# A change to a kernel

A Trainium2 kernel in raw Bass. Each change is traced through the code before it is run; then its result is given, and at the end why.

## The inputs

From the reference program:

~~~python
D_MODEL = 1024
BATCH = 1
SEQ = 1024
DEPTH = 1
BLOCK = 128
HEAD_DIM = 64
A_HEADS = 4
A_QK = 32
A_V = 2 * A_QK
B_QHEADS = 4
B_KVHEADS = 2
B_WINDOW = 128
C_PATTERNS = ((128, 1), (512, 4), (2048, 16))
C_HEADS = 4
D_HEADS = 4
D_TOPK_MAX = 256
IDX_HEADS = 8
IDX_DIM = 32
REL_BUCKETS = 32
REL_MAX_DIST = 2048
A_BIAS0 = 0
B_BIAS0 = A_BIAS0 + A_HEADS
C_BIAS0 = B_BIAS0 + B_QHEADS
D_BIAS0 = C_BIAS0 + len(C_PATTERNS) * C_HEADS
N_BIAS_HEADS = D_BIAS0 + D_HEADS
N_BRANCH = 4
BRANCH_WIDTH = 256
N_EXPERTS = 16
N_GROUPS = 4
EXPERTS_PER_GROUP = N_EXPERTS // N_GROUPS
TOP_K = 2
GROUP_SCORE_TOPK = 2
D_FF_EXPERT = 256
MOE_BLOCK = 128
DEEPNORM_ALPHA = (2 * DEPTH) ** 0.25
DEEPNORM_BETA = (8 * DEPTH) ** -0.25
IN_WIDTH = sum(w for _, w in IN_SPLITS)
kernel_name = 'hybrid_gated_four_mixer_deepnorm_moe'
_drawn_inputs = setup_inputs
def setup_inputs(seed: int = 0) -> dict:
    key = jax.random.key(seed)
    ks = jax.random.split(key, 21)
    L, D, E, F = DEPTH, D_MODEL, N_EXPERTS, D_FF_EXPERT
    def nrm(k, shape, s):
        return jax.random.normal(k, shape, jnp.float32) * s
    return {
        'x': nrm(ks[0], (BATCH, SEQ, D), 1.0),
        'c': nrm(ks[1], (BATCH, D), 1.0),
        'rel_table': nrm(ks[2], (REL_BUCKETS, N_BIAS_HEADS), 0.5),
        'w_router': nrm(ks[3], (D, E), D ** -0.5),
        'b_router': nrm(ks[4], (E,), 0.01),
        'w_ada': nrm(ks[5], (L, D, 6 * D), 0.1 * D ** -0.5),
        'b_ada': nrm(ks[6], (L, 6 * D), 0.01),
        'w_in': nrm(ks[7], (L, D, IN_WIDTH), D ** -0.5),
        'a_lambda_q': nrm(ks[8], (L, 2, A_QK), 0.1),
        'a_lambda_k': nrm(ks[9], (L, 2, A_QK), 0.1),
        'a_subln_g': 1.0 + nrm(ks[10], (L, A_V), 0.01),
        'b_sinks': nrm(ks[11], (L, B_QHEADS), 0.5),
        'w_branch': nrm(ks[12], (L, N_BRANCH, BRANCH_WIDTH, D), BRANCH_WIDTH ** -0.5),
        'w_out': nrm(ks[13], (L, D, D), DEEPNORM_BETA * D ** -0.5),
        'ln1_g': 1.0 + nrm(ks[14], (L, D), 0.01),
        'ln1_b': nrm(ks[15], (L, D), 0.01),
        'w_exp_gate': nrm(ks[16], (L, E, D, F), D ** -0.5),
        'w_exp_up': nrm(ks[17], (L, E, D, F), D ** -0.5),
        'w_exp_down': nrm(ks[18], (L, E, F, D), DEEPNORM_BETA * F ** -0.5),
        'ln2_g': 1.0 + nrm(ks[19], (L, D), 0.01),
        'ln2_b': nrm(ks[20], (L, D), 0.01),
    }
def setup_inputs(seed=0):
    import zlib
    import numpy as np
    out = dict(_drawn_inputs(seed))
    spreads = {}
    factors = {'a_subln_g': 7.229, 'b_sinks': 23.08, 'ln2_g': 32.247, 'ln2_b': 33.487}
    for name, (base, spread) in spreads.items():
        noise = np.random.default_rng([zlib.crc32(name.encode()), seed]).standard_normal(out[name].shape)
        drawn = base * np.exp(spread * noise) if base else spread * noise
        out[name] = __import__('jax').numpy.asarray(drawn.astype(out[name].dtype))
    for name, factor in factors.items():
        out[name] = (out[name] * factor).astype(out[name].dtype)
    return out
~~~

## The kernel

This version passes the check below. Parts that the changes do not touch are left out, as marked.

~~~python
import math
from contextlib import ExitStack
import numpy as np
import concourse.bass as bass
from concourse import mybir
F32 = mybir.dt.float32
ALU = mybir.AluOpType
ACT = mybir.ActivationFunctionType
AX = mybir.AxisListType
P = 128
D = 1024
S = 1024
KT = D // P
NT = S // P
HALF = 512
HD = 64
NE = 16
FF = 256
NB = 2 * S // P + NE - 1
ALPHA = 2.0 ** 0.25
EPS = 1e-5
LAM0 = 0.8 - 0.6 * math.exp(0.0)
TOPK = 256
MASKED = -1.0e30
TAKEN = -3.0e38
LOWEST = -3.4e38
SPLITS = (("a_q", 256), ("a_k", 256), ("a_v", 256), ("b_q", 256), ("b_k", 128), ("b_v", 128),
          ("c_q", 768), ("c_k", 768), ("c_v", 768), ("d_q", 256), ("d_k", 64), ("d_v", 64),
          ("i_q", 256), ("i_k", 32), ("i_w", 8), ("gate", 4096))
COL = {}
for _n, _w in SPLITS:
    COL[_n] = sum(w for _, w in SPLITS[:len(COL)])
IN_WIDTH = sum(w for _, w in SPLITS)
TABLES = (("A", 0, 1024, 1023, 1, 1023), ("B", 4, 256, 255, 1, 127), ("C0", 8, 256, 255, 1, 128),
          ("C1", 12, 256, 255, 4, 128), ("C2", 16, 128, 127, 8, 127), ("D", 20, 1024, 1023, 1, 1023))
TAB_OFF, _o = {}, 0
for _t in TABLES:
    TAB_OFF[_t[0]] = _o
    _o += _t[2] + P
TAB_W = _o
def table_constants():
    onehot = np.zeros((32, TAB_W), np.float32)
    mask = np.zeros((4, TAB_W), np.float32)
    for name, _, width, d0, dil, most in TABLES:
# ... lines 45 to 60 left out
    return dict(before=(p[:, None] < p[None, :]).astype(np.float32), ones=np.ones((P, P), np.float32),
                iota_row=np.broadcast_to(p, (P, P)).copy(),
                token_id=(p[:, None] + P * np.arange(NT, dtype=np.float32)[None, :]), onehot=onehot, tabmask=mask, headsel=sel.reshape(4, 256), blockones=blockones,
                ident=np.eye(P, dtype=np.float32), causal=tri, iota=iota)
N_TAB = sum(-(-(x[2] + P) // HALF) for x in TABLES)
def build(nc, t, out, scratch):
    ctx = ExitStack()
    with ctx:
        def sb(name, shape, dt=F32):
            return ctx.enter_context(nc.sbuf_tensor(name, shape, dt))
        def sem(name):
            return ctx.enter_context(nc.semaphore(name))
        KB = 256
        uT_ = sb("uT", [P, KT, S])
        oT_ = sb("oT", [P, 4, 2, S])
        ring_ = sb("ring", [P, 2, KT * HALF])
        qkv_ = sb("qkv", [P, 32 * KB])
        strips_ = sb("strips", [P, 30 * KB])
        SR = sb("SR", [P, 4, S])
        PT = sb("PT", [P, 2, S])
# ... lines 81 to 86 left out
        badaT = sb("badaT", [P, 48])
        modT = sb("modT", [P, 48])
        cT = sb("cT", [P, 2, KT])
        lamq = sb("lamq", [32, 2, 2])
# ... lines 91 to 112 left out
        ring = [ring_[:, i, :].rearrange("p (k n) -> p k n", k=KT) for i in range(2)]
        qT = qkv_[:, 0:2 * S].rearrange("p (a s) -> p a s", a=2)
        kT = qkv_[:, 2 * S:4 * S].rearrange("p (a s) -> p a s", a=2)
        V = qkv_[:, 4 * S:6 * S].rearrange("p (t n) -> p t n", t=NT)
# ... lines 117 to 129 left out
        pb = [ctx.enter_context(nc.psum_tensor(f"pb{i}", [P, HALF], F32)) for i in range(2)]
        psS = [ctx.enter_context(nc.psum_tensor(f"psS{i}", [P, S], F32)) for i in range(2)]
        psT = ctx.enter_context(nc.psum_tensor("psT", [P, S], F32))
        XG, XT, YB = (qkv_[:, 2 * i * S:2 * (i + 1) * S].rearrange("p (r s) -> p r s", r=2) for i in range(3))
        SIG, HN, HT = (qkv_[:, 6 * S + i * HALF:6 * S + (i + 1) * HALF].rearrange("p (r s) -> p r s", r=2) for i in range(3))
        before, ones, iota_row = (SR[:, 3, i * P:(i + 1) * P] for i in range(3))
# ... lines 136 to 139 left out
        small = strips_[:, 6 * S + 11 * P:6 * S + 12 * P]
        pair = [(psT[:, 0:HALF], psT[:, HALF:S]), (pb[0][:], pb[1][:])]
        const_in = sem("const_in")
        x_in = sem("x_in")
        piece_step, piece_summed = sem("piece_step"), sem("piece_summed")
        vecs_in, vecs_T, c_ready = sem("vecs_in"), sem("vecs_T"), sem("c_ready")
        w_landed = [sem("w_landed0"), sem("w_landed1")]
        ada_used = sem("ada_used")
        ada_summed = sem("ada_summed")
        w_used = sem("w_used")
        cond_ready = sem("cond_ready")
        lam_ops = sem("lam_ops")
        lam_sum = sem("lam_sum")
        lam_exp = sem("lam_exp")
        mod_sum = sem("mod_sum")
        mod_ready = sem("mod_ready")
        out_ready, out_taken = sem("out_ready"), sem("out_taken")
        tab_ready, tab_taken, tab_out = sem("tab_ready"), sem("tab_taken"), sem("tab_out")
        stripD_in = sem("stripD_in")
        ada_in = [sem("ada_in0"), sem("ada_in1")]
        shifted_out = sem("shifted_out")
        strip_in, stripAD_in = sem("strip_in"), sem("stripAD_in")
        scores_ready, scores_taken = sem("scores_ready"), sem("scores_taken")
# ... lines 163 to 200 left out
        silu_ready, pool_step, gather_go = sem("silu_ready"), sem("pool_step"), sem("gather_go")
        phase = sem("phase")
        dve_step, act_step = sem("dve_step"), sem("act_step")
        w = t["w_in"][0]
        def ada(c):
            return [(t["w_ada"][0], HALF * c, HALF, 0)]
        chunks = [ada(c) for c in range(4)]
        chunks.append([(w, COL["i_q"], 256, 0)] + [(w, COL["i_k"], 32, 256 + 32 * r) for r in range(4)]
                      + [(w, COL["i_w"], 8, 384)])
        PROJ = {}
        WITH_ADA = ("C0", "C1", "C2", "A")
        def branch_chunks(name, q, k, v):
            PROJ[name] = len(chunks)
            chunks.append([(w, q, 256, 0)] + k)
            chunks.append([v])
        bk, dk = COL["b_k"], COL["d_k"]
        branch_chunks("B", COL["b_q"], [(w, bk, 64, 256), (w, bk, 64, 320), (w, bk + 64, 64, 384),
# ... lines 218 to 223 left out
        ORDER = ("B", "C0", "C1", "C2", "A", "D")
        VCOLS = {"A": 256, "B": 128, "C0": 256, "C1": 256, "C2": 256, "D": 64}
        KCOLS = {"A": 2, "B": 2, "C0": 2, "C1": 2, "C2": 2, "D": 1}
        BASE = {"B": 0, "C0": 32, "C1": 64, "C2": 96, "A": 128, "D": 192}
        N_IDX = 8 * (NT - 2)
        def units(name):
            for j in range(NT):
                for h in range(4):
                    if name in "AD":
                        yield h, j, 0, j + 1
                    elif name == "C1":
                        yield h, j, j - j % 2, j + 1
                    elif name == "C2":
                        yield h, j, j, j + 1
                    else:
                        yield h, j, max(0, j - 1), j + 1
        def pt_banks(k0, k1):
            return -(-(k1 - k0) // 4)
# ... lines 242 to 247 left out
        def bias_strip(name, h, n):
            if name in "AD":
                return stripAD[:, h, S - n:S]
            if name == "B":
                return stripB[:, h, 256 - n:256]
            g = int(name[1])
            return stripC[g][:, h, 256 - n:256] if g < 2 else stripC[g][:, h, 0:P]
        def idx_tile(j):
            at = sum((i + 1) * P for i in range(2, j))
            return isel[:, at:at + (j + 1) * P]
        def tile_tokens(ap, name, j):
            if name == "C1":
                return ap.rearrange("p (a r) -> p r a", r=4)[:, j // 2, (j % 2) * P:(j % 2) * P + P]
            if name == "C2":
                return ap.rearrange("p (a r) -> p r a", r=8)[:, j, :]
            return ap[:, j * P:(j + 1) * P]
        def half_in_order(dst, src, name, hf):
            if name in ("C1", "C2"):
                r = 4 if name == "C1" else 8
                n = HALF // r
                return (dst.rearrange("p (r a) -> p r a", r=r)[:, :, hf * n:(hf + 1) * n],
                        src.rearrange("p (a r) -> p r a", r=r))
            return dst[:, hf * HALF:(hf + 1) * HALF], src
        def rows_to_tokens(dst, src, name, hf):
            if name in ("C1", "C2"):
                r = 4 if name == "C1" else 8
                return (dst.rearrange("p (a r) -> p r a", r=r)[:, hf * r // 2:(hf + 1) * r // 2, :],
                        src.rearrange("p (r a) -> p r a", r=r // 2))
            return dst[:, hf * HALF:(hf + 1) * HALF], src
        RAW = {"A": 0, "B": 1, "C0": 2, "C1": 0, "C2": 3, "D": 3}
        def stand(eng, n):
            eng.drain().then_inc(phase, 1)
            eng.wait_ge(phase, 5 * n)
# ... lines 281 to 283 left out
        picked = strips_[:, 6 * S + 7 * P:6 * S + 8 * P]
        earlier = PT[:, 1, 0:(NT + 1) * NE]
        topw, rank, blk, moved = (PT[:, 1, 2 * P + 2 * NT * i:2 * P + 2 * NT * (i + 1)] for i in range(4))
        blk_sum = PT[:, 1, 3 * P:3 * P + NB]
        blk_new = PT[:, 1, 3 * P + 32:3 * P + 32 + NB]
        blk_tmp = PT[:, 1, 3 * P + 64:3 * P + 64 + NB]
        blk_cmp = PT[:, 1, HALF:HALF + NB * NE].rearrange("p (b e) -> p b e", e=NE)
        ada_acc = oT_[:, 0, :, :].rearrange("p a s -> p (a s)")
        ada_w = [PT[:, i, :].rearrange("p (k n) -> p k n", n=P) for i in range(2)]
        onehot = SR[0:32, :, :].rearrange("p r s -> p (r s)")[:, 0:TAB_W]
        relt = PT[0:32, 0, 0:24]
        bcols = SR[:, 0:2, :].rearrange("p r (c n) -> p (r c n)", n=64)
        fac = [SR[0:4, g, :] for g in range(3)]
        fmax = SR[0:4, 3, :]
        fden = [PT[0:4, 0, :], PT[0:4, 1, :], bm[0:4, 0, :]]
        N_CONST = 12
        vecs = PT[0:56, 1, HALF:HALF + P]
        down_all = isel[:, 0:4 * S].rearrange("p (r n) -> p r n", r=2)
        def refill(b):
            return not isinstance(b, int) or b >= 2
        def blocks(eng, step_of):
            step_of(0, 0, 0)
            step_of(1, 1, 1)
            step_of(2, 0, 2)
            step_of(3, 1, 3)
            with eng.Fori(2, NB // 2) as i:
                step_of(i * 2, 0, 2)
                step_of(i * 2 + 1, 1, 3)
            step_of(NB - 1, 0, NB - 1)
        OUTS = {"A": 16 + 6 + NT + 32 + 5 * (8 + NT + 32)}
        ADA_AT = {name: 16 + 6 + NT + 8 * i + (i + 1) * (8 + NT + 32) for i, name in enumerate(WITH_ADA)}
        def strip(eng, dst, name, h, s):
            width = {x[0]: x[2] for x in TABLES}[name]
            c0 = TAB_OFF[name] + P - 1
            src = scratch["shifted"][h, 0:P * (TAB_W + P)].rearrange("(p n) -> p n", p=P)[:, c0:c0 + width]
            eng.dma_start(dst, src).then_inc(s, 16)
        block = ctx.enter_context(nc.Block())
        @block.sync
        def _(sp):
            def chunk(n):
                if 2 <= n < 6:
                    sp.wait_ge(ada_used, n - 1)
                elif n >= 6:
                    sp.wait_ge(w_used, n - 5)
                for src, c0, wd, at in chunks[n]:
                    sp.dma_start(ring[n % 2][:, :, at:at + wd],
                                 src[:, c0:c0 + wd].rearrange("(k p) n -> p k n", p=P)).then_inc(w_landed[n % 2], 16)
            chunk(0)
            chunk(1)
            for n in range(2, 5):
                chunk(n)
            sp.wait_ge(tab_taken, N_TAB)
            sp.dma_start(scratch["gtab"], isel[0:4, 0:TAB_W]).then_inc(tab_out, 16)
            sp.wait_ge(tab_out, 16)
            for h in range(4):
                sp.dma_start(scratch["shifted"][h, 0:P * (TAB_W + P + 1)].rearrange("(p n) -> p n", p=P)[:, 0:TAB_W],
                             scratch["gtab"][h:h + 1, :].broadcast_to([P, TAB_W])).then_inc(shifted_out, 16)
            chunk(5)
            sp.wait_ge(shifted_out, 64)
            for h in range(4):
                strip(sp, stripB[:, h, :], "B", h, strip_in)
                for g in range(3):
                    strip(sp, stripC[g][:, h, :], f"C{g}", h, strip_in)
                strip(sp, stripAD[:, h, :], "A", h, stripAD_in)
            for n in range(6, PROJ["C0"] + 2):
                chunk(n)
            for i, name in enumerate(WITH_ADA):
                for m in range(8):
                    sp.wait_ge(out_ready, ADA_AT[name] + max(0, 2 * m - 2))
                    if name == "A" and m == 0:
                        sp.wait_ge(norm_taken, 4 + 24)
                    c0 = 2 * D + (8 * i + m) * P
                    sp.dma_start(ada_w[m % 2], t["w_ada"][0][:, c0:c0 + P].rearrange("(k p) n -> p k n", p=P)
                                 ).then_inc(ada_in[m % 2], 16)
                for n in range(PROJ[name] + 2, PROJ[name] + 4):
                    chunk(n)
            stand(sp, 1)
            sp.wait_ge(gcols_out, 32)
            for r, src in enumerate((scratch["gates"][0:1, :], t["ln1_g"], t["ln1_b"],
                                     scratch["gates"][1:2, :], t["ln2_g"], t["ln2_b"])):
                sp.dma_start(rows[:, r, :], src.broadcast_to([P, D])).then_inc(rows_in, 16)
            for d in range(KT):
                if d >= 2:
# ... lines 367 to 417 left out
        def _(pe):
# ... lines 419 to 425 left out
            last_pt = {0: 0, 1: 0}
            def landed(n):
                pe.wait_ge(w_landed[n % 2], 16 * sum(len(chunks[i]) for i in range(n % 2, n + 1, 2)))
            def bank():
                if n_out >= 2:
                    pe.wait_ge(out_taken, n_out - 1)
                return pb[n_out % 2]
            def norm_bank():
                if n_norm >= 2:
                    pe.wait_ge(norm_taken, n_norm - 1)
                return psT[:, (n_norm % 2) * HALF:(n_norm % 2 + 1) * HALF]
            pe.wait_ge(vecs_in, 48)
            nc.tensor.transpose(psT[:, 0:56], vecs, ident[0:56, 0:56]).then_inc(vecs_T, 1)
            pe.wait_ge(const_in, 16 * N_CONST)
            n = 0
            for name, h0, width, *_ in TABLES:
                for c in range(0, width + P, HALF):
                    wd = min(HALF, width + P - c)
                    if n >= 2:
                        pe.wait_ge(tab_taken, n - 1)
                    at = TAB_OFF[name] + c
                    mm(psS[n % 2][0:4, 0:wd], PT[0:32, 0, h0:h0 + 4], onehot[:, at:at + wd],
                       start=True, stop=True).then_inc(tab_ready, 1)
                    n += 1
            pe.wait_ge(lam_ops, 1)
            mm(psT[:, HALF:HALF + 2], PT[0:32, 1, 0:P], PT[0:32, 1, P:P + 2], start=True, stop=True).then_inc(lam_sum, 1)
            for m in range(2 * KT):
                if m % 4 == 0:
                    pe.wait_ge(ada_summed, m // 4 + 1)
                last = mm(psT[:, m:m + 1], ada_acc[:, m * P:(m + 1) * P], ones_col[:], start=True, stop=True)
            last.then_inc(mod_sum, 1)
            pe.wait_ge(x_in, 16 * NT)
            for k in range(KT):
                for hf in range(2):
                    o = bank()
                    for q in range(4):
                        last = nc.tensor.transpose(o[:, q * P:(q + 1) * P], xn[:, 4 * hf + q, k * P:(k + 1) * P], ident[:])
                    last.then_inc(out_ready, 1)
                    n_out += 1
            pe.wait_ge(out_taken, n_out)
            def project_T(n, cols, with_ada=False):
                nonlocal n_out, n_ada
                for c in range(cols):
                    for hf in range(2):
                        o = bank()
                        for k in range(KT):
                            last = mm(o[:], ring[n % 2][:, k, c * P:(c + 1) * P], uT[:, k, hf * HALF:(hf + 1) * HALF],
                                      start=(k == 0), stop=(k == KT - 1))
                        last.then_inc(out_ready, 1)
                        n_out += 1
                        if with_ada:
                            i = n_ada % 2
                            pe.wait_ge(piece_summed, n_ada + 1)
                            mm(bank()[:, 0:1], ada_w[i][:, 0, :], ones_col[:], start=True, stop=True).then_inc(out_ready, 1)
                            n_out += 1
                            n_ada += 1
            def project_V(n, name, cols, at=0):
                nonlocal n_out
                for j in range(NT):
                    o = bank()
                    for k in range(KT):
                        last = mm(o[:, 0:cols], tile_tokens(uT[:, k, :], name, j), ring[n % 2][:, k, at:at + cols],
                                  start=(k == 0), stop=(k == KT - 1))
                    last.then_inc(out_ready, 1)
                    n_out += 1
            landed(4)
            project_T(4, 3)
            project_V(4, "I", 8, 384)
            pe.drain().then_inc(w_used, 1)
            pe.wait_ge(out_taken, n_out)
            for j in range(2, NT):
                for h in range(8):
                    if s >= 2:
                        pe.wait_ge(relu_taken, s - 1)
                    r = 32 * (h % 4)
                    for c in range(0, (j + 1) * P, HALF):
                        wd = min(HALF, (j + 1) * P - c)
                        last = mm(psS[s % 2][:, c:c + wd], qT[r:r + 32, h // 4, j * P:(j + 1) * P],
                                  ikT[r:r + 32, c:c + wd], start=True, stop=True)
                    last.then_inc(scores_ready, 1)
                    s += 1
            pe.wait_ge(relu_taken, s)
            for name in ORDER:
                n = PROJ[name]
                landed(n)
                project_T(n, 2 + KCOLS[name], name in WITH_ADA)
                pe.drain().then_inc(w_used, 1)
                landed(n + 1)
                project_V(n + 1, name, VCOLS[name])
                pe.drain().then_inc(w_used, 1)
                pe.wait_ge(out_taken, n_out)
                todo = list(units(name))
# ... lines 518 to 551 left out
                def weigh_values(i):
                    nonlocal n_out
                    h, j, k0, k1 = todo[i]
                    u = ORDER.index(name) * 32 + i
                    pe.wait_ge(pT_copied, BANKS[BASE[name] + (2 * i if name == "A" else i)])
                    o = bank()
                    vh = {"B": h // 2, "D": 0}.get(name, h)
                    for q in range(k0, k1):
                        last = mm(o[0:64, 0:P], V[:, q, vh * HD:(vh + 1) * HD],
                                  PT[:, u % 2, (q - k0) * P:(q - k0 + 1) * P], start=(q == k0), stop=(q == k1 - 1))
                    last.then_inc(out_ready, 1)
                    n_out += 1
# ... lines 564 to 582 left out
                if name == "C2":
# ... lines 584 to 593 left out
                    for g in range(3):
                        for pr in range(2):
                            for hf in range(2):
                                mm(norm_bank(), hsel[:, pr, :], fac[g][:, hf * HALF:(hf + 1) * HALF],
                                   start=True, stop=True).then_inc(norm_ready, 1)
                                n_norm += 1
                if name == "A":
                    for i in range(4):
                        pe.wait_ge(sq_ready, i + 1)
                        mm(norm_bank(), bones[:], bm[:, i % 2, 0:HALF], start=True, stop=True).then_inc(norm_ready, 1)
                        n_norm += 1
                if n_norm:
# ... lines 606 to 629 left out
            def to_vT(j):
                nonlocal n_out
                pe.wait_ge(x1_ready, j + 1)
                for hf in range(2):
                    o = bank()
                    for q in range(4):
                        k = 4 * hf + q
                        last = nc.tensor.transpose(o[:, q * P:(q + 1) * P], x1[:, j, k * P:(k + 1) * P], ident[:])
                    last.then_inc(out_ready, 1)
                    n_out += 1
# ... lines 640 to 662 left out
            mm(pb[0][:, 0:P], ones, earlier[:, 0:P], start=False, stop=True)
            mm(pb[0][:, P:P + NE], ones, earlier[:, P:P + NE], start=True, stop=True).then_inc(ranks, 1)
            pe.wait_ge(hots_ready, 1)
            for c in range(2 * NT):
# ... lines 667 to 670 left out
            def rows_T(b, r, least):
                pe.wait_ge(xg_in[r], (b // 2 + 1) * 16 if isinstance(b, int) else b * 8 + (16 - 8 * r))
                if refill(b + 1):
                    pe.wait_ge(xt_taken, b)
                for k in range(KT):
                    last = nc.tensor.transpose(psT[:, k * P:(k + 1) * P], XG[:, r, k * P:(k + 1) * P], ident[:])
                last.then_inc(xt_ready, 1)
            def pe_slot(b):
                return bass.ds(pe.value_load(block_slot[0:1, bass.ds(b, 1)], min_val=0, max_val=1), 1)
            def gate_up(b, r, slot):
                pe.wait_ge(e_in[r], (b // 2 + 1) * 48 if isinstance(b, int) else b * 24 + (48 - 24 * r))
                pe.wait_ge(xt_taken, b + 1)
                if refill(b):
                    pe.wait_ge(ht_taken, b - 1)
                for k in range(KT):
                    last = mm(pb[r][:], XT[:, r, k * P:(k + 1) * P], ring_[:, slot, k * HALF:(k + 1) * HALF],
                              start=(k == 0), stop=(k == KT - 1))
                last.then_inc(gu_ready, 1)
            def hidden_T(b, r):
                pe.wait_ge(h_ready, b + 1)
                for f in range(2):
                    last = nc.tensor.transpose(pb[r][:, f * P:(f + 1) * P], HN[:, r, f * P:(f + 1) * P], ident[:])
                last.then_inc(ht_ready, 1)
            def down(b, r, slot):
                pe.wait_ge(ht_taken, b + 1)
                if refill(b):
                    pe.wait_ge(yb_ready, b - 1)
                for c in range(2):
                    for f in range(2):
                        last = mm(psS[r][:, c * HALF:(c + 1) * HALF], HT[:, r, f * P:(f + 1) * P],
                                  down_all[:, slot, f * S + c * HALF:f * S + (c + 1) * HALF], start=(f == 0), stop=(f == 1))
                last.then_inc(down_ready, 1)
            def pe_block(b, r, least):
                slot = pe_slot(b)
                slot_before = pe_slot(b - 1) if least >= 1 else None
                if least < NB - 1:
                    rows_T(b + 1, 1 - r, least + 1)
                gate_up(b, r, slot)
                if least >= 1:
                    down(b - 1, 1 - r, slot_before)
                hidden_T(b, r)
# ... lines 712 to 715 left out
        def _(act):
            fn = nc.scalar.activation
            n_out = n_self = n_pt = n_vT = 0
            def take(dst, src, scale=1.0, bias=None):
                nonlocal n_out
                act.wait_ge(out_ready, n_out + 1)
                if bias is None:
                    ins = fn(dst, src, ACT.Copy, scale=scale)
                else:
                    ins = fn(dst, src, ACT.Identity, scale=scale, bias=bias)
                ins.then_inc(out_taken, 1)
                n_out += 1
            def nxt():
                return pb[n_out % 2]
# ... lines 730 to 732 left out
            for a, b in ((lamq[:, 0, :], t["a_lambda_q"][0].rearrange("m d -> d m")),
# ... lines 734 to 739 left out
                         (sink[:], t["b_sinks"][0:1, :].broadcast_to([P, 4]))):
                act.dma_start(a, b, allow_slow_non_contiguous=True).then_inc(const_in, 16)
            for j in range(NT):
                act.dma_start(xn[:, j, :], t["x"][0, j * P:(j + 1) * P, :]).then_inc(x_in, 16)
            act.wait_ge(c_ready, 1)
            fn(cT[:, 1, :], cT[:, 0, :], ACT.Exp, scale=-1.0).then_inc(act_step, 1)
            act.wait_ge(mod_ready, 1)
            for k in range(KT):
                for hf in range(2):
                    take(uT[:, k, hf * HALF:(hf + 1) * HALF], nxt()[:], scale=modT[:, 8 + k:9 + k], bias=modT[:, k:k + 1])
            act.wait_ge(lam_sum, 1)
            fn(lam[:, 0:2], psT[:, HALF:HALF + 2], ACT.Exp).then_inc(lam_exp, 1)
            for c in range(3):
                for hf in range(2):
# ... lines 754 to 758 left out
            for j in range(2, NT):
                for h in range(8):
                    act.wait_ge(scores_ready, s + 1)
                    if s >= 4:
                        act.wait_ge(relu_used, s - 3)
                    fn(SR[:, s % 4, 0:(j + 1) * P], psS[s % 2][:, 0:(j + 1) * P], ACT.Relu).then_inc(relu_taken, 1)
                    s += 1
            for name in ORDER:
# ... lines 767 to 777 left out
                def exps(i):
                    h, j, k0, k1 = todo[i]
                    n = (k1 - k0) * P
                    for m in range(2 if name == "A" else 1):
                        a = BASE[name] + (2 * i + m if name == "A" else i)
                        act.wait_ge(biased, a + 1)
                        fn(SR[:, a % 4, 0:n], SR[:, a % 4, 0:n], ACT.Exp, bias=negm[:, a:a + 1],
                           accum_out=den[:, a:a + 1]).then_inc(probs_ready, 1)
                def copy_probs(i):
# ... lines 787 to 793 left out
                    for b, c in enumerate(range(k0, k1, 4)):
                        wd = (min(c + 4, k1) - c) * P
                        act.wait_ge(pT_ready, n_pt + 1)
                        fn(PT[:, u % 2, b * HALF:b * HALF + wd], psT[:, b * HALF:b * HALF + wd], ACT.Copy).then_inc(pT_copied, 1)
                        n_pt += 1
                def take_output(i):
                    h, j, k0, k1 = todo[i]
                    dst = tile_tokens(oT[:, RAW[name], h // 2, :], name, j)
                    take(dst[(h % 2) * 64:(h % 2) * 64 + 64], nxt()[0:64, 0:P])
# ... lines 803 to 817 left out
                if name == "A":
                    for i in range(4):
                        act.wait_ge(ms_ready, i + 1)
                        fn(bm[:, i % 2, 0:HALF], bm[:, i % 2, 0:HALF], ACT.Sqrt, bias=epsc[:]).then_inc(rms_ready, 1)
            act.wait_ge(mod_ready, 2)
            for r, c0 in ((0, 16), (1, 40)):
                act.dma_start(scratch["gates"][r].rearrange("(k p) -> p k", p=P), modT[:, c0:c0 + 8],
                              allow_slow_non_contiguous=True).then_inc(gcols_out, 16)
            stand(act, 1)
            for n in range(4 * KT):
                act.wait_ge(gate_ready, n + 1)
                if n >= 4:
                    act.wait_ge(proj_taken, n - 3)
                fn(SR[:, n % 4, :], psS[n % 2][:], ACT.Sigmoid).then_inc(sig_ready, 1)
            stand(act, 2)
            def take_vT(j):
                nonlocal n_out
                for hf in range(2):
                    act.wait_ge(out_ready, n_out + 1)
                    for q in range(4):
                        k = 4 * hf + q
                        ins = fn(vT[:, k, j * P:(j + 1) * P], pb[n_out % 2][:, q * P:(q + 1) * P], ACT.Identity,
                                 scale=modT[:, 32 + k:33 + k], bias=modT[:, 24 + k:25 + k])
                    ins.then_inc(out_taken, 1)
                    n_out += 1
# ... lines 843 to 852 left out
            def take_rows(b, r, least):
                act.wait_ge(xt_ready, b + 1)
                if refill(b):
                    act.wait_ge(gu_ready, b - 1)
                for k in range(KT):
                    ins = fn(XT[:, r, k * P:(k + 1) * P], psT[:, k * P:(k + 1) * P], ACT.Identity,
                             scale=modT[:, 32 + k:33 + k], bias=modT[:, 24 + k:25 + k])
                ins.then_inc(xt_taken, 1)
            def store_results(b, r):
                act.wait_ge(yb_ready, b + 1)
                act.dma_start(scratch["yb"][bass.ds(b * P, P), :] if not isinstance(b, int) else
                              scratch["yb"][b * P:(b + 1) * P, :], YB[:, r, :]).then_inc(yb_out[r], 16)
# ... lines 865 to 884 left out
        def _(pool):
            pool.wait_ge(cond_ready, 1)
            for m in range(32):
                piece = ada_w[m % 2]
                pool.wait_ge(ada_in[m % 2], 16 * (m // 2 + 1))
                nc.gpsimd.tensor_tensor(piece, piece, cT[:, 1, :].unsqueeze(2).broadcast_to([P, KT, P]), ALU.mult
                                        ).then_inc(piece_step, 1)
                for i, n in enumerate((4, 2, 1)):
                    pool.wait_ge(piece_step, 3 * m + i + 1)
                    nc.gpsimd.tensor_tensor(piece[:, 0:n, :], piece[:, 0:n, :], piece[:, n:2 * n, :], ALU.add
                                            ).then_inc(piece_step if n > 1 else piece_summed, 1)
            pool.wait_ge(a_biased, 1)
            for h in range(4):
                strip(pool, stripAD[:, h, :], "D", h, stripD_in)
            pool.wait_ge(stripD_in, 64)
            n = 0
            for j in range(2, NT):
                pool.wait_ge(sel_ready, j - 1)
                for h in range(4):
                    if n >= 2:
                        pool.wait_ge(biased, BASE["D"] + 8 + n - 1)
                    elif n == 0:
                        pool.wait_ge(norm_taken, 4 + 24 + 4)
                        pool.wait_ge(sum_done, 2)
                    wd = (j + 1) * P
                    nc.gpsimd.tensor_tensor(bm[:, n % 2, 0:wd], stripAD[:, h, S - wd:S], idx_tile(j), ALU.add
                                            ).then_inc(bm_ready, 1)
                    n += 1
            stand(pool, 1)
            stand(pool, 2)
            stand(pool, 3)
            pool.wait_ge(x1_out, 16 * NT)
            pool.wait_ge(slots_ready, 1)
            def gather_rows(b, r, least):
                if refill(b):
                    pool.wait_ge(xt_ready, b - 1)
                idx = slot_idx[:, b:b + 1] if isinstance(b, int) else slot_idx[:, bass.ds(b, 1)]
                nc.gpsimd.tensor_copy(slot_now[:, r:r + 1], idx).then_inc(pool_step, 1)
                pool.wait_ge(pool_step, b + 1)
                pool.sem_inc(gather_go, 1)
                nc.gpsimd.indirect_dma_start(XG[:, r, :], None, scratch["x1"],
                                             bass.IndirectOffsetOnAxis(ap=slot_now[:, r:r + 1], axis=0)
                                             ).then_inc(xg_in[r], 16)
            blocks(pool, gather_rows)
            pool.wait_ge(yb_out[0], 16 * (NB // 2 + 1))
            pool.wait_ge(yb_out[1], 16 * (NB // 2))
            for c in range(2 * NT):
                j, m = c // 2, c % 2
                if c >= 4:
                    pool.wait_ge(y_added, c // 2 - 1)
                nc.gpsimd.indirect_dma_start(picks[:, c % 4, :], None, scratch["yb"],
                                             bass.IndirectOffsetOnAxis(ap=dest_idx[:, 8 * m + j:8 * m + j + 1], axis=0)
                                             ).then_inc(pick_in[c % 4], 16)
        @block.vector
        def _(dve):
            v = nc.vector
            n_self = 0
            def step(ins):
                nonlocal n_self
                n_self += 1
                ins.then_inc(dve_step, 1)
                dve.wait_ge(dve_step, n_self)
            v.memset(epsc[:], EPS)
            v.memset(ones_col[:], 1.0)
            dve.wait_ge(vecs_T, 1)
            v.tensor_copy(badaT[:], psT[:, 0:48])
            v.tensor_copy(cT[:, 0, :], psT[:, 48:56]).then_inc(c_ready, 1)
            dve.wait_ge(act_step, 1)
            step(v.tensor_scalar(cT[:, 1, :], cT[:, 1, :], 1.0, None, ALU.add))
            step(v.reciprocal(cT[:, 1, :], cT[:, 1, :]))
            v.tensor_tensor(cT[:, 1, :], cT[:, 1, :], cT[:, 0, :], ALU.mult).then_inc(cond_ready, 1)
            dve.wait_ge(cond_ready, 1)
            for n in range(4):
                acc = ada_acc[:, n * HALF:(n + 1) * HALF]
                dve.wait_ge(w_landed[n % 2], 16 * (n // 2 + 1))
                step(v.tensor_scalar(acc, ring[n % 2][:, 0, :], cT[:, 1, 0:1], None, ALU.mult))
                for k in range(1, KT):
                    step(v.scalar_tensor_tensor(acc, ring[n % 2][:, k, :], cT[:, 1, k:k + 1], acc, ALU.mult, ALU.add))
                dve.sem_inc(ada_used, 1)
                dve.sem_inc(ada_summed, 1)
            dve.wait_ge(const_in, 16 * N_CONST)
            v.memset(PT[0:32, 1, 0:P], 1.0)
            v.tensor_tensor(PT[0:32, 1, P:P + 2], lamq[:, 0, :], lamq[:, 1, :], ALU.mult).then_inc(lam_ops, 1)
            n = 0
            for name, h0, width, *_ in TABLES:
                for c in range(0, width + P, HALF):
                    wd = min(HALF, width + P - c)
                    at = TAB_OFF[name] + c
                    dve.wait_ge(tab_ready, n + 1)
                    v.tensor_tensor(isel[0:4, at:at + wd], psS[n % 2][0:4, 0:wd], isel[0:4, at:at + wd], ALU.add
                                    ).then_inc(tab_taken, 1)
                    n += 1
            dve.wait_ge(mod_sum, 1)
            step(v.tensor_tensor(modT[:, 0:16], psT[:, 0:16], badaT[:, 0:16], ALU.add))
            v.tensor_scalar(modT[:, 8:16], modT[:, 8:16], 1.0, None, ALU.add).then_inc(mod_ready, 1)
            dve.wait_ge(lam_exp, 1)
            step(v.tensor_tensor(lam[:, 2:3], lam[:, 1:2], lam[:, 0:1], ALU.subtract))
            step(v.tensor_scalar(lam[:, 3:4], lam[:, 2:3], -LAM0, None, ALU.add))
            step(v.tensor_scalar(subg[:], subg[:], 1.0 - LAM0, None, ALU.mult))
            dve.wait_ge(tab_out, 16)
            s = 0
            for j in range(2, NT):
                acc = idx_tile(j)
                wd = (j + 1) * P
                for h in range(8):
                    dve.wait_ge(relu_taken, s + 1)
                    if h == 0:
                        ins = v.tensor_scalar(acc, SR[:, s % 4, 0:wd], iw[:, j, 0:1], None, ALU.mult)
                    else:
                        ins = v.scalar_tensor_tensor(acc, SR[:, s % 4, 0:wd], iw[:, j, h:h + 1], acc, ALU.mult, ALU.add)
                    ins.then_inc(relu_used, 1)
                    s += 1
                    dve.wait_ge(relu_used, s)
                step(v.tensor_tensor(acc[:, j * P:], acc[:, j * P:], causal[:], ALU.add))
            def top_k(j, r0=0, r1=TOPK // 8):
                acc = idx_tile(j)
                for _ in range(r0, r1):
                    step(v.max(top8[:], acc))
                    step(v.match_replace(acc, top8[:], acc, TAKEN))
                if r1 == TOPK // 8:
                    v.tensor_scalar(acc, acc, TAKEN, MASKED, ALU.not_equal, ALU.mult).then_inc(sel_ready, 1)
            n_norm = n_diff = 0
            def norm_src():
                nonlocal n_norm
                dve.wait_ge(norm_ready, n_norm + 1)
                n_norm += 1
                return psT[:, ((n_norm - 1) % 2) * HALF:((n_norm - 1) % 2 + 1) * HALF]
            TOPS = {"B": ((2,), (3, 0, 16)), "C0": ((3, 16), (4,)), "C1": ((5,),), "C2": ((6,),), "A": ((7,),), "D": ()}
            for name in ORDER:
# ... lines 1014 to 1019 left out
                if name == "D":
                    step(v.tensor_tensor(modT[:, 16:48], modT[:, 16:48], badaT[:, 16:48], ALU.add))
                    for c0 in (16, 32):
                        step(v.tensor_scalar(modT[:, c0:c0 + 8], modT[:, c0:c0 + 8], 1.0, None, ALU.add))
                    v.tensor_scalar(modT[:, 40:48], modT[:, 40:48], 1.0, None, ALU.add).then_inc(mod_ready, 1)
                    dve.wait_ge(stripD_in, 64)
                for i, (h, j, k0, k1) in enumerate(units(name)):
                    wd = (k1 - k0) * P
                    maps = 2 if name == "A" else 1
                    for m in range(maps):
# ... lines 1030 to 1042 left out
                        dve.wait_ge(scores_taken, a + 1)
                        v.tensor_scalar(negm[:, a:a + 1], mx[:, a:a + 1], -1.0, None, ALU.mult).then_inc(biased, 1)
                    if name == "A":
                        if i == 31:
# ... lines 1047 to 1073 left out
                if name == "C2":
                    for g in range(3):
                        for st in (fac[g], fden[g]):
                            for hf in range(2):
                                dst, src = rows_to_tokens(st, norm_src()[0:4, :], f"C{g}", hf)
                                v.tensor_copy(dst, src).then_inc(norm_taken, 1)
                    dve.wait_ge(norm_taken, n_norm)
                    step(v.tensor_tensor(fmax, fac[0], fac[1], ALU.max))
# ... lines 1082 to 1133 left out
            def layer_norm(dst, tmp, r, n):
                for hf in range(2):
                    ins = v.bn_stats(stats[:, 0, hf, :], tmp[:, hf * HALF:(hf + 1) * HALF])
                    step(ins)
                step(v.bn_aggr(mv[:, 0, :], stats[:, 0, :, :].rearrange("p a b -> p (a b)")))
                dve.sem_inc(var_ready, 1)
                dve.wait_ge(sd_ready, n + 1)
                step(v.reciprocal(sd[:, 1:2], sd[:, 0:1]))
                step(v.tensor_scalar(dst, tmp, mv[:, 0, 0:1], sd[:, 1:2], ALU.subtract, ALU.mult))
                step(v.tensor_tensor(dst, dst, rows[:, r, :], ALU.mult))
                return v.tensor_tensor(dst, dst, rows[:, r + 1, :], ALU.add)
            dve.wait_ge(rows_in, 96)
            tmp = SR[:, 2, :]
            for j in range(NT):
                dve.wait_ge(y_ready, j + 1)
                v.tensor_tensor(tmp, psS[j % 2][:], rows[:, 0, :], ALU.mult).then_inc(y_taken, 1)
                dve.wait_ge(y_taken, j + 1)
                dve.wait_ge(xr_in[j % 2], 16 * (j // 2 + 1))
# ... lines 1152 to 1157 left out
            R = [route[:, i] for i in range(11)]
# ... lines 1159 to 1177 left out
            def first_best(mask, vals, n, tmp_):
                iot = iota[:, 0:n].unsqueeze(1).broadcast_to([P, NT, n])
                spread = c1.unsqueeze(2).broadcast_to([P, NT, n])
                step(v.tensor_reduce(c1, vals, AX.X, ALU.max))
                step(v.tensor_tensor(tmp_, vals, spread, ALU.is_equal))
                step(v.tensor_tensor(tmp_, tmp_, iot, ALU.mult))
                step(v.tensor_reduce(c1, tmp_, AX.X, ALU.min))
                step(v.tensor_tensor(mask, iot, spread, ALU.is_equal))
# ... lines 1186 to 1256 left out
            def results(b, r, least):
                dve.wait_ge(down_ready, b + 1)
                if refill(b):
                    dve.wait_ge(yb_out[r], b // 2 * 16 if isinstance(b, int) else b * 8 - 8 * r)
                v.tensor_copy(YB[:, r, :], psS[r][:]).then_inc(yb_ready, 1)
            def dve_block(b, r, least):
                dve.wait_ge(gsig_ready, b + 1)
                v.tensor_tensor(SIG[:, r, :], pb[r][:, 0:FF], SIG[:, r, :], ALU.mult).then_inc(silu_ready, 1)
                dve.wait_ge(silu_ready, b + 1)
                if refill(b):
                    dve.wait_ge(ht_ready, b - 1)
                v.tensor_tensor(HN[:, r, :], pb[r][:, FF:2 * FF], SIG[:, r, :], ALU.mult).then_inc(h_ready, 1)
                if least >= 1:
                    results(b - 1, 1 - r, least - 1)
# ... lines 1271 to 1285 left out
_INS = ['x', 'c', 'rel_table', 'w_router', 'b_router', 'w_ada', 'b_ada', 'w_in', 'a_lambda_q', 'a_lambda_k',
        'a_subln_g', 'b_sinks', 'w_branch', 'w_out', 'ln1_g', 'ln1_b', 'w_exp_gate', 'w_exp_up', 'w_exp_down',
        'ln2_g', 'ln2_b']
def kernel(**inputs):
# ... lines 1290 to 1294 left out
    t = {name: nc.dram_tensor(f"in_{name}", a.shape, mybir.dt.from_np(a.dtype), kind="ExternalInput").ap()
         for name, a in arrays.items()}
    out = nc.dram_tensor("out", (1, S, D), F32, kind="ExternalOutput").ap()
    scratch = {"gtab": nc.dram_tensor("gtab", (4, TAB_W), F32, kind="Internal").ap(),
               "shifted": nc.dram_tensor("shifted", (4, P * (TAB_W + P + 1)), F32, kind="Internal").ap(),
               "x1": nc.dram_tensor("x1_rows", (S, D), F32, kind="Internal").ap(),
               "yb": nc.dram_tensor("block_results", (NB * P, D), F32, kind="Internal").ap(),
               "gates": nc.dram_tensor("gate_rows", (2, D), F32, kind="Internal").ap()}
# ... lines 1303 to 1306 left out
~~~

## The check

Each version is built for the chip and then run in the instruction-level simulator with its race detector on. The run must end, and the outputs must be finite and agree with the reference within bounds. A version can fail by a data race, a semaphore race, a deadlock, NaN or inf, wrong values, a read of memory that it has not written, or a refusal by the build. The simulator fills memory that was never written with NaN and refuses most reads of bytes that still belong to an earlier tile.

## Change 1, to the kernel above

~~~diff
--- before.py
+++ after.py
@@ -1,5 +1,6 @@
 import math
 from contextlib import ExitStack
+from itertools import islice
 import numpy as np
 import concourse.bass as bass
 from concourse import mybir
@@ -144,6 +145,7 @@
         piece_step, piece_summed = sem("piece_step"), sem("piece_summed")
         vecs_in, vecs_T, c_ready = sem("vecs_in"), sem("vecs_T"), sem("c_ready")
         w_landed = [sem("w_landed0"), sem("w_landed1")]
+        ada_uT_in = [sem("ada_uT_in0"), sem("ada_uT_in1")]
         ada_used = sem("ada_used")
         ada_summed = sem("ada_summed")
         w_used = sem("w_used")
@@ -204,7 +206,7 @@
         w = t["w_in"][0]
         def ada(c):
             return [(t["w_ada"][0], HALF * c, HALF, 0)]
-        chunks = [ada(c) for c in range(4)]
+        chunks = [ada(0), ada(1)]
         chunks.append([(w, COL["i_q"], 256, 0)] + [(w, COL["i_k"], 32, 256 + 32 * r) for r in range(4)]
                       + [(w, COL["i_w"], 8, 384)])
         PROJ = {}
@@ -288,6 +290,7 @@
         blk_new = PT[:, 1, 3 * P + 32:3 * P + 32 + NB]
         blk_tmp = PT[:, 1, 3 * P + 64:3 * P + 64 + NB]
         blk_cmp = PT[:, 1, HALF:HALF + NB * NE].rearrange("p (b e) -> p b e", e=NE)
+        ada_uT = [uT_[:, 4 * i:4 * i + 4, :].rearrange("p a (b n) -> p (a b) n", n=HALF) for i in range(2)]
         ada_acc = oT_[:, 0, :, :].rearrange("p a s -> p (a s)")
         ada_w = [PT[:, i, :].rearrange("p (k n) -> p k n", n=P) for i in range(2)]
         onehot = SR[0:32, :, :].rearrange("p r s -> p (r s)")[:, 0:TAB_W]
@@ -321,31 +324,33 @@
         @block.sync
         def _(sp):
             def chunk(n):
-                if 2 <= n < 6:
+                if 2 <= n < 4:
                     sp.wait_ge(ada_used, n - 1)
-                elif n >= 6:
-                    sp.wait_ge(w_used, n - 5)
+                elif n >= 4:
+                    sp.wait_ge(w_used, n - 3)
                 for src, c0, wd, at in chunks[n]:
                     sp.dma_start(ring[n % 2][:, :, at:at + wd],
                                  src[:, c0:c0 + wd].rearrange("(k p) n -> p k n", p=P)).then_inc(w_landed[n % 2], 16)
             chunk(0)
             chunk(1)
-            for n in range(2, 5):
-                chunk(n)
+            for i in range(2):
+                sp.dma_start(ada_uT[i], ada(2 + i)[0][0][:, (2 + i) * HALF:(3 + i) * HALF]
+                             .rearrange("(k p) n -> p k n", p=P)).then_inc(ada_uT_in[i], 16)
+            chunk(2)
+            chunk(3)
             sp.wait_ge(tab_taken, N_TAB)
             sp.dma_start(scratch["gtab"], isel[0:4, 0:TAB_W]).then_inc(tab_out, 16)
             sp.wait_ge(tab_out, 16)
             for h in range(4):
                 sp.dma_start(scratch["shifted"][h, 0:P * (TAB_W + P + 1)].rearrange("(p n) -> p n", p=P)[:, 0:TAB_W],
                              scratch["gtab"][h:h + 1, :].broadcast_to([P, TAB_W])).then_inc(shifted_out, 16)
-            chunk(5)
             sp.wait_ge(shifted_out, 64)
             for h in range(4):
                 strip(sp, stripB[:, h, :], "B", h, strip_in)
                 for g in range(3):
                     strip(sp, stripC[g][:, h, :], f"C{g}", h, strip_in)
                 strip(sp, stripAD[:, h, :], "A", h, stripAD_in)
-            for n in range(6, PROJ["C0"] + 2):
+            for n in range(4, PROJ["C0"] + 2):
                 chunk(n)
             for i, name in enumerate(WITH_ADA):
                 for m in range(8):
@@ -436,17 +441,6 @@
                 return psT[:, (n_norm % 2) * HALF:(n_norm % 2 + 1) * HALF]
             pe.wait_ge(vecs_in, 48)
             nc.tensor.transpose(psT[:, 0:56], vecs, ident[0:56, 0:56]).then_inc(vecs_T, 1)
-            pe.wait_ge(const_in, 16 * N_CONST)
-            n = 0
-            for name, h0, width, *_ in TABLES:
-                for c in range(0, width + P, HALF):
-                    wd = min(HALF, width + P - c)
-                    if n >= 2:
-                        pe.wait_ge(tab_taken, n - 1)
-                    at = TAB_OFF[name] + c
-                    mm(psS[n % 2][0:4, 0:wd], PT[0:32, 0, h0:h0 + 4], onehot[:, at:at + wd],
-                       start=True, stop=True).then_inc(tab_ready, 1)
-                    n += 1
             pe.wait_ge(lam_ops, 1)
             mm(psT[:, HALF:HALF + 2], PT[0:32, 1, 0:P], PT[0:32, 1, P:P + 2], start=True, stop=True).then_inc(lam_sum, 1)
             for m in range(2 * KT):
@@ -463,7 +457,7 @@
                     last.then_inc(out_ready, 1)
                     n_out += 1
             pe.wait_ge(out_taken, n_out)
-            def project_T(n, cols, with_ada=False):
+            def project_T(n, cols, with_ada=False, between=()):
                 nonlocal n_out, n_ada
                 for c in range(cols):
                     for hf in range(2):
@@ -473,6 +467,8 @@
                                       start=(k == 0), stop=(k == KT - 1))
                         last.then_inc(out_ready, 1)
                         n_out += 1
+                        for _ in islice(between, 2):
+                            pass
                         if with_ada:
                             i = n_ada % 2
                             pe.wait_ge(piece_summed, n_ada + 1)
@@ -488,11 +484,28 @@
                                   start=(k == 0), stop=(k == KT - 1))
                     last.then_inc(out_ready, 1)
                     n_out += 1
-            landed(4)
-            project_T(4, 3)
-            project_V(4, "I", 8, 384)
+            def tables():
+                n = 0
+                for name, h0, width, *_ in TABLES:
+                    for c in range(0, width + P, HALF):
+                        wd = min(HALF, width + P - c)
+                        if n >= 2:
+                            pe.wait_ge(tab_taken, n - 1)
+                        at = TAB_OFF[name] + c
+                        mm(psS[n % 2][0:4, 0:wd], PT[0:32, 0, h0:h0 + 4], onehot[:, at:at + wd],
+                           start=True, stop=True).then_inc(tab_ready, 1)
+                        n += 1
+                        yield
+            landed(2)
+            pe.wait_ge(const_in, 16 * N_CONST)
+            tab = tables()
+            project_T(2, 3, between=tab)
+            for _ in tab:
+                pass
+            project_V(2, "I", 8, 384)
             pe.drain().then_inc(w_used, 1)
             pe.wait_ge(out_taken, n_out)
+            pe.wait_ge(tab_taken, N_TAB)
             for j in range(2, NT):
                 for h in range(8):
                     if s >= 2:
@@ -953,18 +966,22 @@
             step(v.tensor_scalar(cT[:, 1, :], cT[:, 1, :], 1.0, None, ALU.add))
             step(v.reciprocal(cT[:, 1, :], cT[:, 1, :]))
             v.tensor_tensor(cT[:, 1, :], cT[:, 1, :], cT[:, 0, :], ALU.mult).then_inc(cond_ready, 1)
+            dve.wait_ge(const_in, 16 * N_CONST)
+            v.memset(PT[0:32, 1, 0:P], 1.0)
+            v.tensor_tensor(PT[0:32, 1, P:P + 2], lamq[:, 0, :], lamq[:, 1, :], ALU.mult).then_inc(lam_ops, 1)
             dve.wait_ge(cond_ready, 1)
             for n in range(4):
                 acc = ada_acc[:, n * HALF:(n + 1) * HALF]
-                dve.wait_ge(w_landed[n % 2], 16 * (n // 2 + 1))
-                step(v.tensor_scalar(acc, ring[n % 2][:, 0, :], cT[:, 1, 0:1], None, ALU.mult))
+                src = ring[n] if n < 2 else ada_uT[n - 2]
+                dve.wait_ge(w_landed[n] if n < 2 else ada_uT_in[n - 2], 16)
+                step(v.tensor_scalar(acc, src[:, 0, :], cT[:, 1, 0:1], None, ALU.mult))
                 for k in range(1, KT):
-                    step(v.scalar_tensor_tensor(acc, ring[n % 2][:, k, :], cT[:, 1, k:k + 1], acc, ALU.mult, ALU.add))
+                    step(v.scalar_tensor_tensor(acc, src[:, k, :], cT[:, 1, k:k + 1], acc, ALU.mult, ALU.add))
                 dve.sem_inc(ada_used, 1)
                 dve.sem_inc(ada_summed, 1)
-            dve.wait_ge(const_in, 16 * N_CONST)
-            v.memset(PT[0:32, 1, 0:P], 1.0)
-            v.tensor_tensor(PT[0:32, 1, P:P + 2], lamq[:, 0, :], lamq[:, 1, :], ALU.mult).then_inc(lam_ops, 1)
+            dve.wait_ge(mod_sum, 1)
+            step(v.tensor_tensor(modT[:, 0:16], psT[:, 0:16], badaT[:, 0:16], ALU.add))
+            v.tensor_scalar(modT[:, 8:16], modT[:, 8:16], 1.0, None, ALU.add).then_inc(mod_ready, 1)
             n = 0
             for name, h0, width, *_ in TABLES:
                 for c in range(0, width + P, HALF):
@@ -974,9 +991,6 @@
                     v.tensor_tensor(isel[0:4, at:at + wd], psS[n % 2][0:4, 0:wd], isel[0:4, at:at + wd], ALU.add
                                     ).then_inc(tab_taken, 1)
                     n += 1
-            dve.wait_ge(mod_sum, 1)
-            step(v.tensor_tensor(modT[:, 0:16], psT[:, 0:16], badaT[:, 0:16], ALU.add))
-            v.tensor_scalar(modT[:, 8:16], modT[:, 8:16], 1.0, None, ALU.add).then_inc(mod_ready, 1)
             dve.wait_ge(lam_exp, 1)
             step(v.tensor_tensor(lam[:, 2:3], lam[:, 1:2], lam[:, 0:1], ALU.subtract))
             step(v.tensor_scalar(lam[:, 3:4], lam[:, 2:3], -LAM0, None, ALU.add))
~~~

### Trace

1. The diff in order.
- `islice` is imported, and the semaphore pair `ada_uT_in` is added.
- `chunks` starts with two w_ada entries instead of four, so the index chunk is 2, B is 3 and 4, and C0 is 5 and 6.
- `ada_uT` views both halves of `uT_` as [P, 8, 512].
- SP: the waits in `chunk` are renumbered, two DMAs go to `uT_`, chunks 2 and 3 are issued before the table wait, and the later range is 4..6.
- PE: the table matmuls (psS, SR one-hot, PT row 0) leave the start and become a generator run inside the index `project_T`. The const_in wait moves, and a `tab_taken` wait is added before the scores.
- DVE: the lambda operands (PT row 1) move ahead of the ada sums, which read ring then `uT_`. The modT work moves ahead of the table adds.

2. View shapes. `uT_[:, 0:4, :]` holds 4 x 1024 = 4096 floats per partition. With n=512, b=2 and (a b)=8, which matches the source `(k p) n -> p k n` with 8 x 512. For i=1, rows 4:8 are used. The columns are (2+i)*512 to (3+i)*512, so 1024..1535 and 1536..2047, the same as the old `ada(2)` and `ada(3)`. No size changes; SBUF does not grow.

3. Who else touches `uT_` early? The printed writer is ACT: `take(uT[:, k, ...], ..., scale=modT...)`, after `act.wait_ge(mod_ready, 1)`. The chain is: DMA lands, DVE waits `ada_uT_in[n-2]` >= 16, every DVE read goes through `step`, which waits on its own increment, then `ada_summed` reaches 4. PE waits 4 at m=12 and sends `mod_sum`, DVE sends `mod_ready`, and ACT writes. DMA write, DVE read and ACT write are therefore ordered. Could the x tile share these bytes? PE transposes xn into pb and ACT writes uT from k=0 while xn rows are still needed, so sharing would already break the printed loop. Its exact definition is left out.

4. Ring reuse. DVE n=0 waits `w_landed[0]` >= 16, n=1 waits `w_landed[1]` >= 16. Chunk 2 into ring[0] waits `ada_used` >= 1, and chunk 3 into ring[1] waits `ada_used` >= 2. Each follows the last stepped read of its slot. Neither can add to `w_landed` before the DVE wait it might disturb has passed.

5. Landed counts. `landed(2)` is 16 * (len(chunks[0]) + len(chunks[2])) = 16 * (1 + 6) = 112. Chunk 2 has six DMAs: i_q, four i_k, i_w. Chunk 4 is the next to add to `w_landed[0]`, and it waits `w_used` >= 1, raised by `pe.drain()` after the index projection. So 112 can be met only by chunks 0 and 2. `landed(3)` sums chunks 1 and 3; chunk 5 waits `w_used` >= 2, after B's projection. Chunk 6 waits 3. In the C0 round, chunks 7 and 8 wait 4 and 5, the values that old chunks 9 and 10 had. B's parity stays 1 (3 in place of 5). `w_used` still rises 1 + 12 times.

6. Generator by hand. TABLES give 3+1+1+1+1+3 = 10 pieces. `project_T(2, 3, between=tab)` has six halves. Each `islice(between, 2)` takes at most two items and does not pull a third. Halves 1 to 5 issue pieces 0..9; the sixth resumes after the last yield and ends. The drain loop then finds nothing. For other calls, `islice((), 2)` is empty. `n` and `name` are local to `tables`, so the `n` parameter of `project_T` is unharmed.

7. psS slots. Piece 0 uses psS[0], piece 1 psS[1]. Piece 2 waits `tab_taken` >= 1, piece 5 waits 4, piece 9 waits 8: in each case the add of piece n-2 is finished. After them, `pe.wait_ge(tab_taken, N_TAB)` stands before the first score matmul in psS[0]. Without it, scores s=0 and s=1 would have had no guard, since `relu_taken` is waited only for s >= 2. The projections write pb, separate banks, and each pb group is complete before a table matmul is issued.

8. Do the one-hot and relt bytes survive until the later read? SR is next written by ACT Relu after `scores_ready`, which is behind the N_TAB wait on PE. PT[:, 0] is next written by B's `copy_probs`, which follows B's scores, though its lines are partly left out; `ada_w[0]`, whose DMA waits `out_ready` >= 78 (16+6+8+48), comes after B. DVE's early memset and product touch PT row 1, columns 0..129, apart from relt in row 0 and from vecs at 512..639. Whether an index destination such as ikT shares PT cannot be read, as its definition is left out; nothing printed indicates it.

9. Removed `const_in` wait on PE. Between the old and new place PE runs the lambda matmul, mod matmuls and x transposes. The lambda matmul waits `lam_ops`, which DVE raises only after its own `const_in` wait of 192. So later PE work still stands behind the constants. `ones_col` is covered by `ada_summed`; ident was already read after `vecs_in`. Tables have the wait again directly. ACT issues its printed constant DMAs before `c_ready`, so the earlier DVE wait depends on nothing later from DVE.

10. psT banks. DVE copies psT[:, 0:56] before `lam_ops`. The lambda matmul writes column 512 on, in the second bank. The mod matmuls write columns 0..15 after `ada_summed`, and DVE reads after `mod_sum`. ACT's Exp of column 512 waits `lam_sum`. PE writes neither psT bank during those reads: its next work is in pb. cT[:, 1] is written with the increment of `cond_ready`, and that wait remains before the first ada step.

11. Could the reordering make a cycle? DVE reaches `mod_sum` after the sums; PE needs only `lam_ops` and `ada_summed` for it. Then `mod_ready` frees ACT, which takes 16 transposes, and PE waits `out_taken` 16. PE then needs chunk 2 (needs `ada_used` 1) and produces `tab_ready`; DVE is at its table loop and answers with `tab_taken`. ACT passes `lam_sum` at once and takes the projections. Piece 3 waits `tab_taken` 2, supplied with no help from SP. SP passes chunk 3 by `ada_used` 2, then waits `tab_taken` 10, writes gtab and raises `tab_out`. DVE waits that only after its adds and `lam_exp`. Had DVE kept the tables ahead of modT, PE would have been stuck on `mod_ready`; the moved block avoids that.

12. isel. Adds write isel[0:4, 0:3712]; SP reads it after `tab_taken` 10; DVE's index accumulation waits `tab_out` 16. The strips are loaded after `shifted_out` 64, later than before, and chunk 4's wait comes behind them. Their issue needs no `w_used`, so B's bias strips cannot be blocked by it.

13. Counts that SP relies on: table matmuls do not raise `out_ready`, and the index phase still gives 6+8, so `ADA_AT` holds. `load_weights` is left out; whether it uses chunk totals is unseen, but printed totals are derived from `chunks`.

14. Weighing. No fault is found. The riskiest new access is the DMA of weights into `uT_`, closed by `act.wait_ge(mod_ready, 1)` at the end of the sum chain; next is the late table use of psS, closed by `pe.wait_ge(tab_taken, N_TAB)`. The residue is aliasing in left-out definitions. The forecast is a pass.

Verdict before the run: it passes the check (chance of passing: 88 in 100).

### Result

The version passed the check.

## Why change 1 passed

A near version failed with a data race:

~~~text
PsumBankConflict: PSUM bank conflict (core 0): PE WRITE(psS0) and the earlier DVE READ(psS0) both use PSUM bank 2, partitions 0-31, and nothing orders them: the earlier instruction is DVE instruction #52 and engine PE is only synchronized with DVE instructions through #51.
Prior Instruction I-9341 : DVE TensorTensor wait:S[tab_ready]>=9 out=[dt.float32@isel_set+3072:[[4224, 4], [1, 512]]] in=[dt.float32@psS0_set:[[1024, 4], [1, 512]], dt.float32@isel_set+3072:[[4224, 4], [1, 512]]] op=AluOpType.add  update:S[tab_taken]++1
[cut]
~~~

From that version to this one:

~~~diff
--- before.py
+++ after.py
@@ -506,4 +506,5 @@
             pe.drain().then_inc(w_used, 1)
             pe.wait_ge(out_taken, n_out)
+            pe.wait_ge(tab_taken, N_TAB)
             for j in range(2, NT):
                 for h in range(8):
~~~

The easiest break is the reuse of `psS`. The change moves the ten table matmuls into the index projection, directly ahead of the score matmuls, which also write `psS[s % 2]`. Inside `tables()`, piece n waits `tab_taken` >= n-1, so the last such wait, before piece 9, is for 8. The adds of pieces 8 and 9 are still open when the generator ends. Scores s=0 and s=1 have no wait of their own, since `relu_taken` is waited only from s=2, and `pe.wait_ge(out_taken, n_out)` counts ACT's takes, not DVE's adds. Only `pe.wait_ge(tab_taken, N_TAB)` orders them.

The near version lacks that one line. Its message names DVE #52, waiting `tab_ready` >= 9 and writing `isel` from element 3072: piece 8, the middle part of table D, read from `psS0`. PE is synchronized only through #51, piece 7's add, which matches the wait for 8. The PE write to `psS0` is likely score s=0.

In the kernel before the change, DVE raised `mod_ready` after all table adds, and ACT's takes and PE's `out_taken` wait stood behind it. Moving the modT block ahead of the adds removed that order. The deciding rule is in the message and the code; the Trainium skill's PSUM page also makes overlapping access by two engines to one bank and quadrant a hardware error.

The trace in hindsight. The forecast was right. Step 7 decided it: `tab_taken` reaches only 8 through the piece waits, s=0 and s=1 carry no wait, and the N_TAB wait closes both slots. The recount agrees: 3+1+1+1+1+3 = 10 pieces, `landed(2)` 112, `out_ready` 78, `const_in` 192. Step 7 did not say what had protected the scores before, namely the `mod_ready` chain. Steps 3, 8 and 13 left doubts on unprinted definitions (xn, ikT, `load_weights`); the pass settles them for the simulator. The cycle described in step 11 for the unmoved modT block was not run.

To carry over. When matmuls that rotate through two PSUM slots are moved next to another user of the same slots, check that the new user waits for the last two readers, because the rotation's own waits stop short of them. Check also whether a block moved on the reading engine used to supply that order indirectly.
